# A change to a kernel

A Trainium2 kernel in raw Bass. Each change is traced through the code before it is run; then its result is given, and at the end why.

## The inputs

From the reference program:

~~~python
D_MODEL = 1024
BATCH = 1
SEQ = 512
DEPTH = 2
N_MIXERS = 2
N_LAYERS_A = (DEPTH + 1) // 2
N_LAYERS_B = DEPTH // 2
MLA_HEADS = 8
QK_NOPE = 128
QK_ROPE = 64
V_DIM = 128
Q_LORA = 384
KV_LORA = 256
ROPE_THETA = 10000.0
SWA_HEADS = 16
SWA_KV_HEADS = 4
SWA_HEAD_DIM = 64
WINDOW = 128
D_FF = 4 * D_MODEL
BLOCK_Q = 128
EPS = 1e-6
DEPTH_2 = 1
HEAD_DIM = 64
HEADS_PER_GROUP = 4
DILATED_GROUPS = ((128, 1), (512, 4), (2048, 16))
N_GROUPS = len(DILATED_GROUPS)
N_ATTN_HEADS = N_GROUPS * HEADS_PER_GROUP
ATTN_WIDTH = N_ATTN_HEADS * HEAD_DIM
ATTN_OUT_WIDTH = HEADS_PER_GROUP * HEAD_DIM
ROT_DIM = HEAD_DIM // 4
ROPE_THETA_2 = 500000.0
BLOCK = 128
POOL_WINDOWS = (2, 4, 8, 16)
POOL_GROUP_WIDTH = 128
POOL_WIDTH = len(POOL_WINDOWS) * POOL_GROUP_WIDTH
N_BRANCHES = 2
IN_WIDTH = 3 * ATTN_WIDTH + POOL_WIDTH + N_BRANCHES * D_MODEL
D_FF_2 = 2816
RMS_EPS = 1e-6
_drawn_inputs = setup_inputs
def setup_inputs(seed=0):
    out = dict(first_inputs(seed))
    for name, value in second_inputs(seed + 1).items():
        if name != "x":
            out[name + "_2"] = value
    return out
def setup_inputs(seed=0):
    import zlib
    import numpy as np
    out = dict(_drawn_inputs(seed))
    spreads = {}
    factors = {'g_mix': 5.706,
     'mla_g_q': 8.0,
     'mla_g_kv': 8.0,
     'swa_b_qkv': 8.0,
     'swa_sinks': 15.22,
     'swa_b_o': 8.0,
     'ffn1_norm_2': 6.457,
     'mix_norm_2': 6.213,
     'pool_scale_2': 18.306,
     'ffn2_norm_2': 25.495,
     'final_norm_2': 7.423}
    for name, (base, spread) in spreads.items():
        noise = np.random.default_rng([zlib.crc32(name.encode()), seed]).standard_normal(out[name].shape)
        drawn = base * np.exp(spread * noise) if base else spread * noise
        out[name] = __import__('jax').numpy.asarray(drawn.astype(out[name].dtype))
    for name, factor in factors.items():
        out[name] = (out[name] * factor).astype(out[name].dtype)
    return out
~~~

## The kernel

This version passes the check below. Parts that the changes do not touch are left out, as marked.

~~~python
import concourse.bass as bass
from concourse import mybir
from contextlib import ExitStack
S = 512
D = 1024
F32 = mybir.dt.float32
F32R = mybir.dt.float32r
I32 = mybir.dt.int32
ALU = mybir.AluOpType
ACT = mybir.ActivationFunctionType
AX = mybir.AxisListType
EPS = 1e-6
KB = 1024
NRAW = 3
NW = 3
NTMP = 6
def flat(w):
    if w is None:
        return []
    if isinstance(w, tuple) and w and isinstance(w[0], str):
        return [w]
    return [t for x in w for t in flat(x)]
class Queues:
    def __init__(self):
        self.q = {e: [] for e in ("sp", "act", "dve", "pool", "pe")}
        self.n = {}
    def _add(self, eng, sem, by, fn, waits):
        tok = None
        if sem is not None:
            self.n[sem] = self.n.get(sem, 0) + by
            tok = (sem, self.n[sem])
        self.q[eng].append((flat(waits), fn, sem, by))
        return tok
    def act(self, fn, *waits):
        return self._add("act", "act", 1, fn, waits)
    def dve(self, fn, *waits):
        return self._add("dve", "dve", 1, fn, waits)
    def pe(self, fn, *waits, sig=False):
        return self._add("pe", "pe" if sig else None, 1, fn, waits)
    def dma(self, sem, out, in_, *waits):
        return self._add("sp", sem, 16, lambda e: e.dma_start(out, in_), waits)
    def play(self, eng, engine, sems):
        seen = {}
        for waits, fn, sem, by in self.q[eng]:
            for s, v in waits:
                if seen.get(s, 0) < v:
                    engine.wait_ge(sems[s], v)
                    seen[s] = v
            ins = fn(engine)
            if sem is not None:
                ins.then_inc(sems[sem], by)
class Ring:
    def __init__(self, n):
        self.n, self.at, self.rel = n, 0, [None] * n
    def take(self):
        i = self.at % self.n
        self.at += 1
        return i
def bass_two_blocks(nc, A, out):
    Q = Queues()
    act, dve, pe, dma = Q.act, Q.dve, Q.pe, Q.dma
    ctx = ExitStack()
    with ctx:
        base = -(-nc.sbuf_base // 64) * 64
        at = [base]
        def place(nbytes):
            o = at[0]
            at[0] += nbytes
            return o
        names = [0]
        def sb(shape, dt, offset):
            names[0] += 1
            return nc.alloc_sbuf_tensor_at(f"t{names[0]}", shape, dt, offset=offset)
        o_raw = place(NRAW * 8 * KB)
        o_hi = place(NW * 8 * KB)
        o_lo = place(NW * 8 * KB)
        o_x = place(16 * KB)
        o_h = place(32 * KB)
        AR = place(64 * KB)
        o_tmp = place(NTMP * 2 * KB)
        o_r = place(2 * KB)
        o_ssq = place(2 * KB)
        o_acc = place(4 * KB)
        o_c = place(3 * 512)
        o_v = place(107 * 4 + 96 * 4 + 20)
        o_mod = place(2 * 48 * 4)
        o_gs = place(4 * 8 * 4)
        o_st = place(4 * 64 * 4)
        assert at[0] <= nc.sbuf_usable_end, at[0]
        RAW = [sb([128, 2048], F32, o_raw + i * 8 * KB) for i in range(NRAW)]
        WHI = [sb([128, 2048], F32R, o_hi + i * 8 * KB) for i in range(NW)]
        WLO = [sb([128, 2048], F32R, o_lo + i * 8 * KB) for i in range(NW)]
        X = sb([128, 8, S], F32, o_x)
        HHI = sb([128, 8, S], F32R, o_h)
        HLO = sb([128, 8, S], F32R, o_h + 16 * KB)
        TMP = [sb([128, S], F32, o_tmp + i * 2 * KB) for i in range(NTMP)]
        RT = sb([128, S], F32, o_r)
        SSQ = sb([128, S], F32, o_ssq)
        ACC = sb([128, D], F32, o_acc)
        CONST = sb([128, 3, 128], F32, o_c)
        ident, ones, rot = CONST[:, 0, :], CONST[:, 1, :], CONST[:, 2, :]
        VEC = sb([128, 107 + 96 + 5], F32, o_v)
        MOD = sb([128, 2, 48], F32, o_mod)
        GS = sb([128, 4, 8], F32, o_gs)
        ST = sb([128, 256], F32, o_st)
        PS = ctx.enter_context(nc.psum_tensor("PS", [128, 8, 512], F32))
        tmps = Ring(NTMP)
        banks = Ring(8)
        V1 = sb([107, 128], F32, AR + 16 * KB)
        V2 = sb([96, 128], F32, AR + 17 * KB)
        XIN = sb([128, 4, D], F32, AR)
        COS = sb([128, S], F32, AR + 60 * KB)
        SIN = sb([128, S], F32, AR + 62 * KB)
        POS = sb([128, S], I32, AR + 20 * KB)
        PA = sb([128, S], F32, AR + 22 * KB)
        PB = sb([128, S], F32, AR + 24 * KB)
        PC = sb([128, S], F32, AR + 26 * KB)
        PD = sb([128, S], F32, AR + 28 * KB)
        rows = {}
        r = 0
        t_vec = None
        for name, ap, k in (
            ("c", A["c"].rearrange("b (j p) -> (b j) p", p=128), 8),
            ("g_mix", A["g_mix"].rearrange("l (j p) -> (l j) p", p=128), 16),
            ("g_mlp", A["g_mlp"].rearrange("l (j p) -> (l j) p", p=128), 16),
            ("g_q", A["mla_g_q"].rearrange("l (j p) -> (l j) p", p=128), 3),
            ("g_kv", A["mla_g_kv"].rearrange("l (j p) -> (l j) p", p=128), 2),
            ("g_final", A["g_final"].rearrange("(j p) -> j p", p=128), 8),
            ("ffn1_norm", A["ffn1_norm_2"].rearrange("l (j p) -> (l j) p", p=128), 8),
            ("mix_norm", A["mix_norm_2"].rearrange("l (j p) -> (l j) p", p=128), 8),
            ("ffn2_norm", A["ffn2_norm_2"].rearrange("l (j p) -> (l j) p", p=128), 8),
            ("final_norm", A["final_norm_2"].rearrange("(j p) -> j p", p=128), 8),
            ("pool_scale", A["pool_scale_2"].rearrange("l (j p) -> (l j) p", p=128), 4),
            ("bq0", A["swa_b_qkv"][:, 0:512].rearrange("l (e j d) -> (l j) e d", e=2, d=64), 4),
            ("bq1", A["swa_b_qkv"][:, 512:1024].rearrange("l (e j d) -> (l j) e d", e=2, d=64), 4),
            ("bk", A["swa_b_qkv"][:, 1024:1280].rearrange("l (j p) -> (l j) p", p=128), 2),
            ("b_o", A["swa_b_o"].rearrange("l (j p) -> (l j) p", p=128), 8),
# ... lines 138 to 147 left out
        t_vec = dma("vec", VEC[:, 203:204], A["k_invf"])
        t_vec = dma("vec", POS[:, :], A["positions"].to_broadcast([128, S]))
        t_x = dma("x", XIN[:, :, :], A["x"].rearrange("b (t p) d -> p (b t) d", p=128))
        def col(name, j=0, k=1):
            return VEC[:, rows[name] + j:rows[name] + j + k]
        def bada(l, v):
            return VEC[:, 107 + l * 48 + v * 8:107 + l * 48 + v * 8 + 8]
# ... lines 155 to 161 left out
        SC = sb([128, 8], F32, AR + 18 * KB)
        CC = sb([128, 8], F32, AR + 19 * KB)
        SILU = sb([128, 8], F32, o_st)
        t = act(lambda e: e.activation(SC[:, :], col("c", 0, 8), ACT.Exp, scale=-1.0), t_v1)
        t = dve(lambda e: e.tensor_scalar(CC[:, :], SC[:, :], 1.0, None, ALU.add), t)
        t = dve(lambda e: e.reciprocal(SC[:, :], CC[:, :]), t)
        SILUC = VEC[:, rows["c"]:rows["c"] + 8]
# ... lines 169 to 177 left out
        def weight(name, ap, kt, ncol, parts=None):
            plan.append(dict(kind="w", name=name, ap=ap, kt=kt, nc=ncol, parts=parts))
        def ada(l, v):
            w = A["w_ada"][l].rearrange("(k p) n -> p k n", p=128)
            for u in range(4):
                plan.append(dict(kind="a", l=l, v=v, u=u, kt=2, nc=D,
                                 ap=w[:, 2 * u:2 * u + 2, v * D:(v + 1) * D]))
        def load():
            it = plan[state["loaded"]]
            state["loaded"] += 1
            i = raw_ring.take()
            it["raw"] = i
            n = it["kt"] * it["nc"]
            it["rawv"] = RAW[i][:, 0:n].rearrange("p (k n) -> p k n", k=it["kt"])
            it["landed"] = dma(f"raw{i}", it["rawv"], it["ap"], raw_ring.rel[i])
        def finish_mod(l, v, t_acc):
# ... lines 194 to 199 left out
            dst = MOD[:, l, v * 8:v * 8 + 8]
            t = dve(lambda e: e.tensor_tensor(dst, PS[:, b, 0:8], bada(l, v), ALU.add), t, t_cols)
            banks.rel[b] = t
            if v in (1, 4):
                which = 2 * l + (v == 4)
                g = col("g_mix" if v == 1 else "g_mlp", 8 * l, 8)
                t = dve(lambda e: e.scalar_tensor_tensor(GS[:, which, :], dst, 1.0, g, ALU.add, ALU.mult), t)
            mod_tok[(l, v)] = t
        def split():
# ... lines 209 to 211 left out
            if it["kind"] == "a":
                t = it.get("prev")
                for kk in range(2):
# ... lines 215 to 221 left out
                    else:
                        t = dve(lambda e, kk=kk, c=c: e.scalar_tensor_tensor(ACC[:, :], raw[:, kk, :], c, ACC[:, :],
                                                                             ALU.mult, ALU.add),
                                it["landed"], state["acc"])
                    state["acc"] = t
# ... lines 227 to 229 left out
            else:
# ... lines 231 to 239 left out
                for dst, src in parts:
                    th.append(act(lambda e, d=dst(hi), s=src(raw): e.activation(d, s, ACT.Copy),
                                  it["landed"], w_ring.rel[i]))
                for (dst, src), t in zip(parts, th):
                    tl.append(dve(lambda e, d=dst(lo), h=dst(hi), s=src(raw):
                                  e.tensor_tensor(d, s, h.bitcast(F32), ALU.subtract), it["landed"], t))
                it["ready"] = [th[-1], tl[-1]]
                raw_ring.rel[it["raw"]] = [th[-1], tl[-1]]
# ... lines 248 to 266 left out
        def done(it, t):
            w_ring.rel[it["slot"]] = t
            while late:
                late.pop(0)()
# ... lines 271 to 287 left out
        def uq_nope(w):
            return w[:, :, 0:256].rearrange("p k (h c) -> p k h c", h=2)
        def uq_rope(w):
            return w[:, :, 256:384].rearrange("p k (h c) -> p k h c", h=2)
# ... lines 292 to 298 left out
        def square(name, w, cols=2, per=512, ks=(4, 4), k0=0):
            for n in range(cols):
                k = k0
                for kt in ks:
                    weight(name, w[:, k:k + kt, n * per:(n + 1) * per], kt, per)
                    k += kt
# ... lines 305 to 309 left out
            def up(q):
                square(f"up{l}", w1[:, :, 1024 * q:1024 * q + 1024])
            def down(q):
                square(f"down{l}", w2, k0=8 * q)
# ... lines 314 to 324 left out
        def pairs(h):
            return (lambda w: w.rearrange("p k (j e d) -> p k j e d", e=2, d=64)[:, :, :, h, :],
                    lambda w: w[:, :, 256 * h:256 * h + 256].rearrange("p k (j d) -> p k j d", d=64))
# ... lines 328 to 335 left out
            def up(blk):
                for g in ((0, 4), (4, 8), (8, 11))[blk:blk + 1]:
                    for c in range(*g):
                        weight("w1", w1[:, :, 256 * c:256 * c + 256], 8, 256)
                        weight("w3", w3[:, :, 256 * c:256 * c + 256], 8, 256)
            def down(blk):
                square("w2", w2, ks=((4, 4), (4, 4), (3, 3))[blk], k0=8 * blk)
# ... lines 343 to 360 left out
        for _ in range(NRAW):
            load()
        def mm3(o, wh, wl, xh, xl, first, last, waits, sig):
            pe(lambda e: e.matmul(o, wh, xh, start=first, stop=False), waits)
            pe(lambda e: e.matmul(o, wh, xl, start=False, stop=False))
            return pe(lambda e: e.matmul(o, wl, xh, start=False, stop=last), sig=sig)
# ... lines 367 to 395 left out
        def take_tmp():
            for _ in range(NTMP):
                i = tmps.take()
                if tmps.rel[i] != "held":
                    break
            rel, tmps.rel[i] = tmps.rel[i], "held"
            assert rel != "held"
            return i, TMP[i], rel
        def sumsq(j, src, t):
            if j == 0:
                sumsq.t = act(lambda e: e.activation(SSQ[:, :], src, ACT.Square), t, ssq_rel[0])
            else:
                i, tm, rel = take_tmp()
                ts = act(lambda e: e.activation(tm[:, :], src, ACT.Square), t, rel)
                sumsq.t = dve(lambda e: e.tensor_tensor(SSQ[:, :], SSQ[:, :], tm[:, :], ALU.add), ts, sumsq.t)
                tmps.rel[i] = sumsq.t
        def rstd(n):
# ... lines 413 to 416 left out
            i, tm, rel = take_tmp()
            t = dve(lambda e: e.tensor_scalar(tm[:, :], PS[:, b, :], 1.0 / n, EPS, ALU.mult, ALU.add), t, rel)
            banks.rel[b] = t
            j, tm2, rel = take_tmp()
# ... lines 421 to 425 left out
        def normed(n, src, src_tok, gain, shift, hi, lo, t_r, after):
            toks = [None] * n
            held = {}
            for j in range(n + 1):
                if j < n:
# ... lines 431 to 433 left out
                    if shift is None:
                        th = act(lambda e, j=j, tm=tm: e.activation(hi(j), tm[:, :], ACT.Copy), t, after)
                    else:
                        th = act(lambda e, j=j, tm=tm: e.activation(hi(j), tm[:, :], ACT.Identity, bias=shift(j)), t,
                                 after)
                    held[j] = (i, tm, t, th)
                    r_rel[0] = t
                if j >= 1:
                    p = j - 1
                    i, tm, t, th = held.pop(p)
                    if shift is None:
                        tl = dve(lambda e, p=p, tm=tm: e.tensor_tensor(lo(p), tm[:, :], hi(p).bitcast(F32),
                                                                       ALU.subtract), t, th, after)
                    else:
                        tl = dve(lambda e, p=p, tm=tm: e.scalar_tensor_tensor(lo(p), tm[:, :], shift(p),
                                                                              hi(p).bitcast(F32), ALU.add,
                                                                              ALU.subtract), t, th, after)
                    tmps.rel[i] = [th, tl]
                    toks[p] = [th, tl]
            return toks
        def modulation(l, v):
            while not ((l, v) in mod_tok and (l, v + 1) in mod_tok):
                if late:
                    late.pop(0)()
                else:
                    split()
        def norm_x(gain, shift):
            t_r = rstd(D)
            h_tok[:] = normed(8, lambda j: X[:, j, :], x_tok, gain, shift,
                              lambda j: HHI[:, j, :], lambda j: HLO[:, j, :], t_r, h_rel[0])
        def hx(k, n):
            return HHI[:, k, :], HLO[:, k, :], h_tok[k]
        def hx_tok(k, n):
            return HHI[:, k, n * 128:(n + 1) * 128], HLO[:, k, n * 128:(n + 1) * 128], h_tok[k]
        def two_parts(hi, lo, src, t, *after):
            th = act(lambda e: e.activation(hi, src, ACT.Copy), t, after)
            tl = dve(lambda e: e.tensor_tensor(lo, src, hi.bitcast(F32), ALU.subtract), t, th, after)
            return [th, tl]
        def add_x(j, b, scale, t, t_scale, stats=True):
            t = dve(lambda e: e.scalar_tensor_tensor(X[:, j, :], PS[:, b, :], scale, X[:, j, :], ALU.mult, ALU.add),
                    t, x_tok[j], t_scale)
            x_tok[j] = [t]
            if stats:
                sumsq(j, X[:, j, :], t)
            return t
        four = [(0, 128), (128, 128), (256, 128), (384, 128)]
        def rotated(dst, b, t, cosv, sinv, rotm, t_tab, after):
            i, tm, rel = take_tmp()
            ta = act(lambda e: e.activation(tm[:, :], PS[:, b, :], ACT.Copy), t, rel)
            b2 = banks.take()
            tp = pe(lambda e: e.matmul(PS[:, b2, :], rotm, tm[:, :], start=True, stop=True), ta, banks.rel[b2], t_tab,
                    sig=True)
            i2, tm2, rel2 = take_tmp()
            t1 = dve(lambda e: e.tensor_tensor(dst, tm[:, :], cosv, ALU.mult), ta, t_tab, after)
            t2 = dve(lambda e: e.tensor_tensor(tm2[:, :], PS[:, b2, :], sinv, ALU.mult), tp, rel2, t_tab)
            banks.rel[b2] = t2
            t3 = dve(lambda e: e.tensor_tensor(dst, dst, tm2[:, :], ALU.add), t1, t2)
            tmps.rel[i] = [tp, t1]
            tmps.rel[i2] = t3
            return ta, t3
        for j in range(8):
            b = banks.take()
            for t4 in range(4):
                t = pe(lambda e, j=j, b=b, t4=t4: e.transpose(PS[:, b, t4 * 128:(t4 + 1) * 128],
                                                              XIN[:, t4, j * 128:(j + 1) * 128], ident),
                       t_x, t_vec, banks.rel[b] if t4 == 0 else None, sig=(t4 == 3))
            t = act(lambda e, j=j, b=b: e.activation(X[:, j, :], PS[:, b, :], ACT.Copy), t)
            banks.rel[b] = t
            x_tok[j] = [t]
            sumsq(j, X[:, j, :], t)
        TWO_PI = 6.283185307179586
        C1, C2 = 6.28125, 0.0019350051879882812
        C3 = TWO_PI - C1 - C2
        MAGIC = 12582912.0
        t = dve(lambda e: e.tensor_copy(PA[:, :], POS[:, :]), t_vec)
        t_ang = dve(lambda e: e.tensor_scalar(PB[:, :], PA[:, :], invf, None, ALU.mult), t)
        t_tab = []
        for dst, quarter in ((SIN, 0.0), (COS, 0.25)):
            t = dve(lambda e, quarter=quarter: e.tensor_scalar(PC[:, :], PB[:, :], 1.0 / TWO_PI, quarter, ALU.mult,
                                                               ALU.add), t_ang, t_tab)
            t = dve(lambda e: e.tensor_scalar(PD[:, :], PC[:, :], MAGIC, None, ALU.add), t)
            t = dve(lambda e: e.tensor_scalar(PC[:, :], PD[:, :], MAGIC, None, ALU.subtract), t)
            t = dve(lambda e: e.scalar_tensor_tensor(PD[:, :], PC[:, :], -C1, PB[:, :], ALU.mult, ALU.add), t)
            t = dve(lambda e: e.scalar_tensor_tensor(PA[:, :], PC[:, :], -C2, PD[:, :], ALU.mult, ALU.add), t)
            t = dve(lambda e: e.scalar_tensor_tensor(PD[:, :], PC[:, :], -C3, PA[:, :], ALU.mult, ALU.add), t)
            t = dve(lambda e, quarter=quarter: e.tensor_scalar(PA[:, :], PD[:, :], quarter * TWO_PI, 3.1415925,
                                                               ALU.add, ALU.min), t)
            t = dve(lambda e: e.tensor_scalar(PD[:, :], PA[:, :], -3.1415925, None, ALU.max), t)
            t_tab = [act(lambda e, dst=dst: e.activation(dst[:, :], PD[:, :], ACT.Sin), t)]
        CMASK = sb([128, 128], F32, AR + 32 * KB)
        t_mask = dma("mask0", CMASK[:, :], A["k_causal"])
        modulation(0, 0)
        norm_x(lambda j: GS[:, 0, j:j + 1], lambda j: MOD[:, 0, j:j + 1])
        CQH = sb([128, 3, S], F32R, AR + 33 * KB)
        CQL = sb([128, 3, S], F32R, AR + 39 * KB)
        CKH = sb([128, 2, S], F32R, AR + 45 * KB)
        CKL = sb([128, 2, S], F32R, AR + 49 * KB)
        KR = sb([128, S], F32, AR + 53 * KB)
        QN = sb([128, 8, S], F32, AR)
        QR = sb([128, 4, S], F32, AR + 16 * KB)
        PBUF = [sb([128, 1280], F32, AR + 24 * KB), sb([128, 1280], F32, AR + 55 * KB)]
        KN = sb([128, 8, S], F32, o_h)
        VV = sb([128, 8, 4, 128], F32, o_h + 16 * KB)
        def low_rank(name, outs, n, gain, hi, lo, width, extra=None):
            held = []
            def evac(m, b, t):
                if m >= n:
                    return extra(b, t)
                i, tm, rel = take_tmp()
                t = act(lambda e: e.activation(tm[:, :], PS[:, b, :], ACT.Copy), t, rel)
                held.append((i, tm, t))
                sumsq(m, tm[:, :], t)
                return t
            linear(name, 2, outs, hx, evac)
            t_r = rstd(width)
            toks = []
            for j, (i, tm, t) in enumerate(held):
                t1 = dve(lambda e, j=j, tm=tm: e.scalar_tensor_tensor(tm[:, :], tm[:, :], gain(j), RT[:, :], ALU.mult,
                                                                      ALU.mult), t, t_r, sumsq.t)
                r_rel[0] = t1
                tt = two_parts(hi[:, j, :], lo[:, j, :], tm[:, :], t1)
                tmps.rel[i] = tt
                toks.append(tt)
            return toks
        cq_tok = low_rank("dq", [(0, 128), (128, 128), (256, 128)], 3, lambda j: col("g_q", j), CQH, CQL, 384)
        kr = {}
        def kr_evac(b, t):
            ta, kr["t"] = rotated(KR[:, :], b, t, COS[:, :], SIN[:, :], rot, t_tab, None)
            return ta
        ck_tok = low_rank("dkv", [(0, 128), (128, 128), (256, 128)], 2, lambda j: col("g_kv", j), CKH, CKL, 256,
                          kr_evac)
        h_free = Q.n["pe"]
        qn_tok, qr_tok = {}, {}
        for p in range(4):
            def evac(n, b, t, p=p):
                if n < 2:
                    h = 2 * p + n
                    t = act(lambda e: e.activation(QN[:, h, :], PS[:, b, :], ACT.Copy), t)
                    qn_tok[h] = t
                    return t
                ta, qr_tok[p] = rotated(QR[:, p, :], b, t, COS[:, :], SIN[:, :], rot, t_tab, None)
                return ta
            linear("uq", 1, [(0, 128), (128, 128), (256, 128)],
                   lambda k, n: (CQH[:, k, :], CQL[:, k, :], cq_tok[k]), evac)
        kn_tok, vv_tok = {}, {}
        for hb in range(2):
            it = use("ukv")
            for hh in range(4):
                h = 4 * hb + hh
                b = banks.take()
                for k in range(2):
                    t = mm3(PS[:, b, :], it["hi"][:, k, 256 * hh:256 * hh + 128],
                            it["lo"][:, k, 256 * hh:256 * hh + 128], CKH[:, k, :], CKL[:, k, :], k == 0, k == 1,
                            [it["ready"], ck_tok[k], banks.rel[b] if k == 0 else None], k == 1)
                t = act(lambda e, h=h, b=b: e.activation(KN[:, h, :], PS[:, b, :], ACT.Copy), t)
                banks.rel[b] = t
                kn_tok[h] = t
            vh = it["hi"].rearrange("p k (h c) -> p k h c", c=256)
            vl = it["lo"].rearrange("p k (h c) -> p k h c", c=256)
            for t4 in range(4):
                b = banks.take()
                ts = slice(t4 * 128, t4 * 128 + 128)
                o = PS[:, b, :].rearrange("p (h c) -> p h c", c=128)
                for k in range(2):
                    t = mm3(o, CKH[:, k, ts], CKL[:, k, ts], vh[:, k, :, 128:256], vl[:, k, :, 128:256],
                            k == 0, k == 1, [banks.rel[b] if k == 0 else None], k == 1)
                tv = dve(lambda e, hb=hb, t4=t4, o=o: e.tensor_copy(VV[:, 4 * hb:4 * hb + 4, t4, :], o), t)
# ... lines 601 to 603 left out
        MSCALE = 192.0 ** -0.5
        SPOS = {0: (1, 0), 1: (2, 0), 2: (1, 128), 3: (0, 0)}
        POFF = [0, 128, 384, 768]
# ... lines 607 to 610 left out
        def m_scores(h):
            off = 64 * (h % 2)
            toks = {}
            for i in (0, 2, 1, 3):
# ... lines 615 to 620 left out
                toks[i] = pe(lambda e, o=o, qs=qs, w=w: e.matmul(o, QR[off:off + 64, h // 2, qs], KR[off:off + 64, 0:w],
                                                                 start=False, stop=True),
                             qr_tok[h // 2], kr["t"], sig=True)
            st = ST[:, 16 * h:16 * h + 16]
            tm = {}
            for i in (0, 2, 1, 3):
                bk, c = SPOS[i]
                d = PS[:, bk, c + 128 * i:c + 128 * i + 128]
                tm[i] = dve(lambda e, d=d: e.tensor_tensor(d, d, CMASK[:, :], ALU.add), toks[0 if i == 2 else i],
                            toks[2] if i == 0 else toks[i], t_mask)
            tx = []
            for i in (0, 2, 1, 3):
                bk, c = SPOS[i]
                s = PS[:, bk, c:c + 128 * (i + 1)]
                tx.append(dve(lambda e, s=s, i=i: e.tensor_reduce(st[:, i:i + 1], s, AX.X, ALU.max), tm[i]))
            tn = dve(lambda e: e.tensor_scalar(st[:, 4:8], st[:, 0:4], -MSCALE, None, ALU.mult), tx)
            P = PBUF[h % 2]
            te = {}
            for i in (0, 2, 1, 3):
                bk, c = SPOS[i]
                w = 128 * (i + 1)
                te[i] = act(lambda e, i=i, bk=bk, c=c, w=w: e.activation(
                    P[:, POFF[i]:POFF[i] + w], PS[:, bk, c:c + w], ACT.Exp, bias=st[:, 4 + i:5 + i], scale=MSCALE,
                    accum_out=st[:, 8 + i:9 + i]), tn, p_rel[h % 2])
            free[0], free[1], free[2] = te[3], [te[0], te[2]], te[1]
            tr = dve(lambda e: e.reciprocal(st[:, 12:16], st[:, 8:12]), list(te.values()))
# ... lines 647 to 652 left out
        def m_values(h):
            P = PBUF[h % 2]
# ... lines 655 to 666 left out
            for bk, n, tok, on in ((3, 512, tl[0], act), (4, 512, tl[3], dve), (5, 256, tl[2], act)):
                i, tm, rel = take_tmp()
                if on is act:
                    t = act(lambda e, bk=bk, n=n, tm=tm: e.activation(tm[:, 0:n], PS[:, bk, 0:n], ACT.Copy), tok, rel)
                else:
                    t = dve(lambda e, bk=bk, n=n, tm=tm: e.tensor_copy(tm[:, 0:n], PS[:, bk, 0:n]), tok, rel)
# ... lines 673 to 694 left out
        def ox(k, n):
            return HHI[:, k, :], HLO[:, k, :], o_tok[k]
# ... lines 697 to 700 left out
        HID = [[sb([128, 8, S], F32R, AR + (2 * i + k) * 16 * KB) for k in range(2)] for i in range(2)]
# ... lines 702 to 708 left out
                    def evac(n, b, t, n2=n2):
                        j = 4 * n2 + n
                        i, tm, rel = take_tmp()
                        ta = act(lambda e: e.activation(tm[:, :], PS[:, b, :], ACT.Relu), t, rel)
                        i2, tm2, rel2 = take_tmp()
                        td = dve(lambda e: e.tensor_tensor(tm2[:, :], tm[:, :], tm[:, :], ALU.mult), ta, rel2)
                        tmps.rel[i] = td
                        tt = two_parts(hi[:, j, :], lo[:, j, :], tm2[:, :], td, hid_rel[q % 2])
                        tmps.rel[i2] = tt
                        hid_tok[q % 2][j] = tt
                        return ta
                    linear(f"up{l}", 2, list(four), hx, evac)
            def down(q):
                hi, lo = HID[q % 2]
                for n2 in range(2):
                    linear(f"down{l}", 2, list(four), lambda k, n: (hi[:, k, :], lo[:, k, :], hid_tok[q % 2][k]),
                           lambda n, b, t: add_x(4 * n2 + n, b, MOD[:, l, 40 + 4 * n2 + n:41 + 4 * n2 + n], t,
                                                 mod_tok[(l, 5)], q == 3))
                hid_rel[q % 2] = ("pe", Q.n["pe"])
# ... lines 728 to 734 left out
        def mod_norm(l, part):
            v = 3 * part
            modulation(l, v)
            norm_x(lambda j: GS[:, 2 * l + part, j:j + 1], lambda j: MOD[:, l, 8 * v + j:8 * v + j + 1])
        def now(eng):
            return (eng, Q.n[eng])
# ... lines 741 to 744 left out
        SQ = sb([128, 8, S], F32, AR)
        SK = sb([128, 2, S], F32, AR + 16 * KB)
        SV = sb([128, 4, 256], F32, AR + 20 * KB)
        DIST = sb([128, 1024], F32, AR + 24 * KB)
        SB2 = [sb([128, 4, 256], F32, AR + 28 * KB), sb([128, 4, 256], F32, AR + 32 * KB)]
        PT2 = [sb([128, 1024], F32, AR + 36 * KB), sb([128, 1024], F32, AR + 40 * KB)]
        BV = sb([128, 256], F32, AR + 44 * KB)
        SINK = sb([128, 16], F32, AR + 45 * KB)
        t_swa = dma("swa", DIST[:, :], A["k_dist"], t_arena)
        t_swa = dma("swa", BV[:, :], A["swa_b_qkv"][:, 1280:1536].to_broadcast([128, 256]))
        t_swa = dma("swa", SINK[:, :], A["swa_sinks"].to_broadcast([128, 16]))
        sq_tok, sk_tok, sv_tok = {}, {}, {}
        for n2 in range(2):
            def evac(n, b, t, n2=n2):
                j = 4 * n2 + n
                sq_tok[j] = act(lambda e: e.activation(SQ[:, j, :], PS[:, b, :], ACT.Identity, bias=col("bq0", j)), t,
                                t_arena)
                return sq_tok[j]
            linear("qkv", 2, list(four), hx, evac)
        ia, ib = use("qkv"), use("qkv")
        for n in range(2):
            b = banks.take()
            for k in range(8):
                it = (ia, ib)[k // 4]
                cs = slice(128 * n, 128 * n + 128)
                t = mm3(PS[:, b, :], it["hi"][:, k % 4, cs], it["lo"][:, k % 4, cs], HHI[:, k, :], HLO[:, k, :],
                        k == 0, k == 7, [it["ready"], h_tok[k], banks.rel[b] if k == 0 else None], k == 7)
            sk_tok[n] = act(lambda e, n=n, b=b: e.activation(SK[:, n, :], PS[:, b, :], ACT.Identity, bias=col("bk", n)),
                            t, t_arena)
            banks.rel[b] = sk_tok[n]
        for t4 in range(4):
            b = banks.take()
            ts = slice(128 * t4, 128 * t4 + 128)
            for k in range(8):
                it = (ia, ib)[k // 4]
                t = mm3(PS[:, b, 0:256], HHI[:, k, ts], HLO[:, k, ts], it["hi"][:, k % 4, 256:512],
                        it["lo"][:, k % 4, 256:512], k == 0, k == 7, [banks.rel[b] if k == 0 else None], k == 7)
            sv_tok[t4] = dve(lambda e, t4=t4, b=b: e.tensor_tensor(SV[:, t4, :], PS[:, b, 0:256], BV[:, :], ALU.add), t,
                             t_swa, t_arena)
            banks.rel[b] = sv_tok[t4]
# ... lines 785 to 791 left out
        def s_scores(h):
# ... lines 793 to 797 left out
            for n in range(4):
                ks = slice(128 * max(n - 1, 0), 128 * max(n - 1, 0) + 256)
                o = PS[:, bk + n // 2, 256 * (n % 2):256 * (n % 2) + 256]
                qs = slice(128 * n, 128 * n + 128)
# ... lines 802 to 805 left out
            B = SB2[h % 2]
            st = ST[:, 16 * (h % 16):16 * (h % 16) + 16]
            t = dve(lambda e: e.scalar_tensor_tensor(B.rearrange("p n k -> p (n k)"), DIST[:, :], -8.0 * slope,
                                                     PS[:, bk:bk + 2, :].rearrange("p n k -> p (n k)"), ALU.mult,
                                                     ALU.add), t, t_swa, sb_rel[h % 2])
            free[bk] = free[bk + 1] = t
            t = dve(lambda e: e.tensor_reduce(st[:, 0:4], B[:, :, :], AX.X, ALU.max), t)
            t = dve(lambda e: e.tensor_scalar(st[:, 4:8], st[:, 0:4], 0.125, SINK[:, h:h + 1], ALU.mult, ALU.max), t)
            t = dve(lambda e: e.tensor_scalar(st[:, 0:4], st[:, 4:8], -1.0, None, ALU.mult), t)
            te = []
            for n in range(4):
                te.append(act(lambda e, n=n: e.activation(B[:, n, :], B[:, n, :], ACT.Exp, bias=st[:, n:n + 1],
                                                          scale=0.125, accum_out=st[:, 8 + n:9 + n]), t))
            te.append(act(lambda e: e.activation(st[:, 12:16], st[:, 0:4], ACT.Exp, bias=SINK[:, h:h + 1]), t))
            t = dve(lambda e: e.tensor_tensor(st[:, 4:8], st[:, 8:12], st[:, 12:16], ALU.add), te)
            t = dve(lambda e: e.reciprocal(st[:, 0:4], st[:, 4:8]), t)
            soft2[h] = dve(lambda e: e.tensor_tensor(B[:, :, :], B[:, :, :],
                                                     st[:, 0:4].unsqueeze(2).to_broadcast([128, 4, 256]), ALU.mult), t)
        def s_values(h):
            B, P = SB2[h % 2], PT2[h % 2]
# ... lines 826 to 832 left out
            ps = PS[:, 4:6, :].rearrange("p n k -> p (n k)")
            t = act(lambda e: e.activation(P[:, 128:1024], ps[:, 128:1024], ACT.Copy), t, pt_rel[h % 2])
            free[4] = free[5] = t
            ob, off = 6 + (h // 2) % 2, 64 * (h % 2)
# ... lines 837 to 855 left out
        GB = sb([128, 8], F32, AR + 46 * KB)
        t_gb = dve(lambda e: e.tensor_tensor(GB[:, :], MOD[:, 1, 16:24], col("b_o", 0, 8), ALU.mult), mod_tok[(1, 2)],
                   t_cols, t_arena)
        for n2 in range(2):
            def evac(n, b, t, n2=n2):
                j = 4 * n2 + n
                i, tm, rel = take_tmp()
                t = dve(lambda e: e.tensor_scalar(tm[:, :], PS[:, b, :], MOD[:, 1, 16 + j:17 + j], GB[:, j:j + 1],
                                                  ALU.mult, ALU.add), t, rel, t_gb)
                t2 = dve(lambda e: e.tensor_tensor(X[:, j, :], X[:, j, :], tm[:, :], ALU.add), t, x_tok[j])
                tmps.rel[i] = t2
                x_tok[j] = [t2]
                sumsq(j, X[:, j, :], t2)
                return t
# ... lines 870 to 873 left out
        def norm_in_place(gain):
            t_r = rstd(D)
            for j in range(8):
                t = dve(lambda e, j=j: e.scalar_tensor_tensor(X[:, j, :], X[:, j, :], gain(j), RT[:, :], ALU.mult,
                                                              ALU.mult), t_r, x_tok[j], sumsq.t)
                r_rel[0] = t
                x_tok[j] = [t]
            for j in range(8):
                sumsq(j, X[:, j, :], x_tok[j])
# ... lines 883 to 915 left out
            def down(blk):
                hi, lo = HID[blk % 2]
                for n2 in range(2):
                    linear("w2", 2, list(four), lambda k, n: (hi[:, k, :], lo[:, k, :], hid_tok[blk % 2][k]),
                           lambda n, b, t: add_x(4 * n2 + n, b, 0.5, t, None, blk == 2))
                hid_rel[blk % 2] = now("pe")
# ... lines 922 to 931 left out
        DQ = sb([128, 12, S], F32, AR)
        DV = sb([128, 4, 768], F32, AR + 24 * KB)
        DM = sb([128, 10, 128], F32, AR + 36 * KB)
        SB3 = [sb([128, 1280], F32, AR + 41 * KB), sb([128, 1280], F32, AR + 46 * KB)]
        PT3 = [sb([128, 1280], F32, AR + 51 * KB), sb([128, 1280], F32, AR + 56 * KB)]
        DCOS = sb([128, S], F32, AR + 51 * KB)
        DSIN = sb([128, S], F32, AR + 53 * KB)
        DROT = sb([128, 128], F32, AR + 55 * KB)
        OHI = sb([128, 2, S], F32R, AR)
        OLO = sb([128, 2, S], F32R, AR + 4 * KB)
# ... lines 942 to 947 left out
            def evac(n, b, t, n3=n3):
                j = 4 * n3 + n
                ta, dq_tok[j] = rotated(DQ[:, j, :], b, t, DCOS[:, :], DSIN[:, :], DROT[:, :], t_dm, t_arena)
                return ta
            linear("qk", 2, list(four), hx, evac)
        dv_tok = {}
        def v_evac(c, w):
            def evac(n, b, t):
                tv = act(lambda e: e.activation(DV[:, n, c:c + w], PS[:, b, 0:w], ACT.Copy), t, t_arena)
                dv_tok.setdefault(n, []).append(tv)
                return tv
            return evac
# ... lines 960 to 965 left out
        SALL = PS[:, 0:3, :].rearrange("p n k -> p (n k)")
        TALL = PS[:, 3:6, :].rearrange("p n k -> p (n k)")
        def blocks(i):
            out = [(0, kb) for kb in ((i - 1, i) if i else (0,))]
            return out + [(1, kb) for kb in range(i + 1)] + [(2, kb) for kb in range(i + 1)]
        def d_scores(s):
# ... lines 972 to 986 left out
            B = SB3[s % 2]
            st = ST[:, 4 * s:4 * s + 4]
            g0 = 2 if i else 1
            tm = []
            for c, n, m0 in ((0, g0, 2 - g0), (g0, i + 1, 5 - i), (g0 + i + 1, i + 1, 9 - i)):
                tm.append(dve(lambda e, c=c, n=n, m0=m0: e.tensor_tensor(
                    B[:, 128 * c:128 * (c + n)], SALL[:, 128 * c:128 * (c + n)],
                    DM[:, m0:m0 + n, :].rearrange("p n k -> p (n k)"), ALU.add), t, t_dm, sb3_rel[s % 2]))
            free[0] = free[1] = free[2] = tm[-1]
            w = 128 * len(bl)
            t = dve(lambda e: e.tensor_reduce(st[:, 0:1], B[:, 0:w], AX.X, ALU.max), tm)
            t = dve(lambda e: e.tensor_scalar(st[:, 1:2], st[:, 0:1], -0.125, None, ALU.mult), t)
            t = act(lambda e: e.activation(B[:, 0:w], B[:, 0:w], ACT.Exp, bias=st[:, 1:2], scale=0.125,
                                           accum_out=st[:, 2:3]), t)
            t = dve(lambda e: e.reciprocal(st[:, 3:4], st[:, 2:3]), t)
            soft3[s] = dve(lambda e: e.tensor_scalar(B[:, 0:w], B[:, 0:w], st[:, 3:4], None, ALU.mult), t)
        do_tok = [None, None]
        def d_values(s):
# ... lines 1005 to 1007 left out
            B, P = SB3[s % 2], PT3[s % 2]
# ... lines 1009 to 1012 left out
            sb3_rel[s % 2] = t
            t = act(lambda e: e.activation(P[:, 0:128 * n], TALL[:, 0:128 * n], ACT.Copy), t, pt3_rel[s % 2])
            free[3] = t
            ob = 6 + j // 2
# ... lines 1017 to 1036 left out
        PZ = sb([128, 2, 16 + S], F32, AR + 40 * KB)
        CNT = sb([128, 4, S], F32, AR + 46 * KB)
        DH = sb([128, 4, S], F32R, AR + 8 * KB)
        DL = sb([128, 4, S], F32R, AR + 16 * KB)
        YH = sb([128, 4, S], F32R, AR + 24 * KB)
        YL = sb([128, 4, S], F32R, AR + 32 * KB)
        t_cnt = dma("cnt", CNT[:, :, :], A["k_cnt"].to_broadcast([128, 4, S]), t_arena)
        t_z = dve(lambda e: e.memset(PZ[:, :, 0:16], 0.0), t_arena)
        d_tok = {}
        pz_rel = [None, None]
        def pz_evac(n, b, t):
            i, tm, rel = take_tmp()
            p0 = act(lambda e: e.activation(tm[:, :], PS[:, b, :], ACT.Copy), t, rel)
            cur = act(lambda e: e.activation(PZ[:, 0, 16:16 + S], PS[:, b, :], ACT.Copy), t, pz_rel, t_arena)
            for step in range(n + 1):
                w = 1 << step
                src, dst = step % 2, 1 - step % 2
                cur = dve(lambda e, w=w, src=src, dst=dst: e.tensor_tensor(
                    PZ[:, dst, 16:16 + S], PZ[:, src, 16:16 + S], PZ[:, src, 16 - w:16 - w + S], ALU.add), cur, t_z,
                    pz_rel)
            fin = (n + 1) % 2
# ... lines 1058 to 1060 left out
            pz_rel[0] = t1
            t2 = dve(lambda e: e.tensor_tensor(tm2[:, :], tm2[:, :], tm[:, :], ALU.subtract), t1, p0)
            tmps.rel[i] = t2
            d_tok[n] = two_parts(DH[:, n, :], DL[:, n, :], tm2[:, :], t2, t_arena)
# ... lines 1065 to 1077 left out
            y_tok[g] = two_parts(YH[:, g, :], YL[:, g, :], tm[:, :], t1, t_arena)
            tmps.rel[i] = y_tok[g]
        done(it, t)
        t_pool = [now("pe"), now("dve"), now("act")]
        MO = [8, 10, 12, 14, 16, 18, 20, 22, 40, 42, 44, 46, 48, 50, 52, 54]
        MH = [sb([128, S], F32R, AR + MO[j] * KB) for j in range(8)]
        ML = [sb([128, S], F32R, AR + MO[8 + j] * KB) for j in range(8)]
        GA = [sb([128, S], F32, AR + (56 + 2 * n) * KB) for n in range(4)]
        ga_rel = [None] * 4
        m_tok = {}
        for n2 in range(2):
            g_tok, a_tok = {}, {}
            def ga_evac(n, b, t):
                g_tok[n] = act(lambda e: e.activation(GA[n][:, :], PS[:, b, :], ACT.Sigmoid), t, t_pool, ga_rel[n])
                return g_tok[n]
            def ba_evac(n, b, t):
                a_tok[n] = dve(lambda e: e.tensor_tensor(GA[n][:, :], GA[n][:, :], PS[:, b, :], ALU.mult), t, g_tok[n])
                return a_tok[n]
            linear("ga", 2, list(four), hx, ga_evac)
            linear("ba", 1, list(four), lambda k, n: (OHI[:, k, :], OLO[:, k, :], do_tok[k]), ba_evac)
            gp = {}
            def gp_evac(n, b, t):
                i, tm, rel = take_tmp()
                ta = act(lambda e: e.activation(tm[:, :], PS[:, b, :], ACT.Sigmoid), t, rel)
                gp[n] = (i, tm, ta)
                return ta
            def bp_evac(n, b, t, n2=n2):
                j = 4 * n2 + n
                i, tm, ta = gp[n]
                t1 = dve(lambda e: e.tensor_tensor(tm[:, :], tm[:, :], PS[:, b, :], ALU.mult), t, ta)
                t2 = dve(lambda e: e.tensor_tensor(tm[:, :], tm[:, :], GA[n][:, :], ALU.add), t1, a_tok[n])
                ga_rel[n] = t2
                m_tok[j] = two_parts(MH[j][:, :], ML[j][:, :], tm[:, :], t2, t_pool)
                tmps.rel[i] = m_tok[j]
                return t1
            linear("gp", 2, list(four), hx, gp_evac)
            linear("bp", 1, list(four), lambda k, n: (YH[:, k, :], YL[:, k, :], y_tok[k]), bp_evac)
        h_rel[0] = now("pe")
        for n2 in range(2):
            linear("out", 2, list(four), lambda k, n: (MH[k][:, :], ML[k][:, :], m_tok[k]),
                   lambda n, b, t: add_x(4 * n2 + n, b, 1.0, t, None))
        glu(lambda j: col("ffn2_norm", j))
        t_arena = [now("pe"), now("dve"), now("act")]
        OUT = sb([128, 4, D], F32, AR)
        t_r = rstd(D)
        t_o = []
        for j in range(8):
            i, tm, rel = take_tmp()
            t = dve(lambda e, j=j, tm=tm: e.scalar_tensor_tensor(tm[:, :], X[:, j, :], col("final_norm", j), RT[:, :],
                                                                 ALU.mult, ALU.mult), t_r, rel, x_tok[j])
            b = banks.take()
            for t4 in range(4):
                t = pe(lambda e, b=b, t4=t4, tm=tm: e.transpose(PS[:, b, t4 * 128:t4 * 128 + 128],
                                                                tm[:, t4 * 128:t4 * 128 + 128], ident),
                       t, banks.rel[b], sig=(t4 == 3)) or t
            tmps.rel[i] = t
            t = act(lambda e, j=j, b=b: e.activation(OUT[:, :, 128 * j:128 * j + 128],
                                                     PS[:, b, :].rearrange("p (t c) -> p t c", t=4), ACT.Copy), t,
                    t_arena)
            banks.rel[b] = t
            t_o.append(t)
        t_out = dma("out", out.rearrange("b (t p) d -> p (b t) d", p=128), OUT[:, :, :], t_o)
        assert state["split"] == len(plan) and not late
        sems = {s: ctx.enter_context(nc.semaphore(f"s_{s}")) for s in Q.n}
        block = ctx.enter_context(nc.Block())
        @block.sync
        def _(e):
            Q.play("sp", e, sems)
            e.wait_ge(sems[t_out[0]], t_out[1])
        @block.scalar
        def _(e):
            Q.play("act", e, sems)
        @block.vector
        def _(e):
            Q.play("dve", e, sems)
        @block.tensor
        def _(e):
            Q.play("pe", e, sems)
_INS = ['x', 'c', 'positions', 'w_ada', 'b_ada', 'g_mix', 'g_mlp', 'mla_w_dq', 'mla_g_q', 'mla_w_uq', 'mla_w_dkv',
        'mla_g_kv', 'mla_w_ukv', 'mla_w_o', 'swa_w_qkv', 'swa_b_qkv', 'swa_sinks', 'swa_w_o', 'swa_b_o', 'w_ff1',
        'w_ff2', 'g_final', 'ffn1_norm_2', 'ffn1_w1_2', 'ffn1_w3_2', 'ffn1_w2_2', 'mix_norm_2', 'w_in_2',
        'w_branch_attn_2', 'w_branch_pool_2', 'pool_w_2', 'pool_scale_2', 'w_out_2', 'ffn2_norm_2', 'ffn2_w1_2',
        'ffn2_w3_2', 'ffn2_w2_2', 'final_norm_2']
def shape_constants():
    import numpy as np
    f = np.float32
    NEG = f(-2.0e38)
    p = np.arange(128)
    q, k = p[:, None], p[None, :]
    ident = np.eye(128, dtype=f)
    rot = np.zeros((128, 128), f)
    drot = np.zeros((128, 128), f)
    for m in range(128):
        d = m % 64
        rot[m + 32 if d < 32 else m - 32, m] = -1.0 if d < 32 else 1.0
        if d < 8:
            drot[m + 8, m] = -1.0
        elif d < 16:
            drot[m - 8, m] = 1.0
    causal = np.where(k <= q, f(0), NEG).astype(f)
    invf = (f(10000.0) ** (-np.arange(32, dtype=f) / f(32))).astype(f)[p % 32][:, None]
    BIG = f(1.0e37)
    own = np.where(k <= q, q - k, BIG).astype(f)
    prev = np.where(q + 128 - k < 128, q + 128 - k, BIG).astype(f)
    pair = np.concatenate([prev, own], 1)
    first = np.concatenate([own, np.full((128, 128), BIG, f)], 1)
    dist = np.concatenate([first, pair, pair, pair], 1)
    def mask(ok):
        return np.where(ok, f(0), NEG).astype(f)
    m4, m16 = (q - k) % 4 == 0, (q - k) % 16 == 0
    low = k <= q
    dil = np.stack([mask(k >= q), mask(low)] + [mask(m4)] * 3 + [mask(m4 & low)] + [mask(m16)] * 3
                   + [mask(m16 & low)], 1)
    inv = (f(500000.0) ** (-np.arange(0, 16, 2, dtype=f) / f(16))).astype(f)
    ang = (np.arange(512, dtype=f)[None, :] * inv[:, None]).astype(f)
    dcos, dsin = np.ones((128, 512), f), np.zeros((128, 512), f)
    for m in range(128):
        if m % 64 < 16:
            dcos[m] = np.cos(ang[m % 8])
            dsin[m] = np.sin(ang[m % 8])
    cnt = np.stack([f(1) / np.minimum(np.arange(1, 513), w).astype(f) for w in (2, 4, 8, 16)])[None]
    return {"k_const": np.stack([ident, np.ones((128, 128), f), rot], 1), "k_causal": causal, "k_invf": invf,
            "k_dist": dist, "k_dil": dil, "k_dcos": dcos, "k_dsin": dsin, "k_drot": drot, "k_cnt": cnt.astype(f)}
def kernel(**inputs):
    import numpy as _np
    import concourse.bacc as _bacc
    from concourse import mybir as _mybir
    from concourse.bass_utils import run_bass_kernel_spmd as _run
    nc = _bacc.Bacc("TRN2", target_bir_lowering=False, num_devices=1)
    arrays, aps = {}, {}
    given = {name: _np.ascontiguousarray(inputs[name]) for name in _INS}
    for name, a in {**given, **shape_constants()}.items():
        a = _np.ascontiguousarray(a)
        arrays[f"in_{name}_dram"] = a
        aps[name] = nc.dram_tensor(f"in_{name}_dram", a.shape, _mybir.dt.from_np(a.dtype), kind="ExternalInput").ap()
    out = nc.dram_tensor("out_0_dram", (1, 512, 1024), _mybir.dt.from_np(_np.dtype("float32")),
                         kind="ExternalOutput").ap()
    bass_two_blocks(nc, aps, out)
    r = _run(nc, [arrays], core_ids=[0])
    return r.results[0]["out_0_dram"]
~~~

## The check

Each version is built for the chip and then run in the instruction-level simulator with its race detector on. The run must end, and the outputs must be finite and agree with the reference within bounds. A version can fail by a data race, a semaphore race, a deadlock, NaN or inf, wrong values, a read of memory that it has not written, or a refusal by the build. The simulator fills memory that was never written with NaN and refuses most reads of bytes that still belong to an earlier tile. The race detector takes semaphore waits and drains, with what follows from them, as order. Queue order serves between TensorE's matmuls and transposes, except in the row-tile case below; on another engine it does not order a compute instruction's write after an earlier compute instruction's read, whatever the distance. It also counts as data races, when nothing orders them, two engines on one PSUM bank and 32-partition quadrant, reads included; two matmuls from different row tiles of one tiling mode into one bank and quadrant; and two Pool instructions in which different Q7 cores both read or both write the same 16 partitions, the cores being counted from each operand's start partition. A wait on an engine's compute instruction covers its earlier compute instructions. Most reads of SBUF or PSUM bytes last written under another tensor's name are refused, padding included.

## Change 1, to the kernel above

~~~diff
--- before.py
+++ after.py
@@ -59,6 +59,8 @@
 def bass_two_blocks(nc, A, out):
     Q = Queues()
     act, dve, pe, dma = Q.act, Q.dve, Q.pe, Q.dma
+    def pool(fn, *w):
+        return Q._add('pool', 'pool', 1, fn, w)
     ctx = ExitStack()
     with ctx:
         base = -(-nc.sbuf_base // 64) * 64
@@ -522,6 +524,14 @@
             t_tab = [act(lambda e, dst=dst: e.activation(dst[:, :], PD[:, :], ACT.Sin), t)]
         CMASK = sb([128, 128], F32, AR + 32 * KB)
         t_mask = dma("mask0", CMASK[:, :], A["k_causal"])
+        t_q = dve(lambda e: e.tensor_tensor_reduce(out=PD[:, 0:128], in0=CMASK[:, :], in1=CMASK[:, :], scale=1.0, scalar=-3e38, op0=ALU.add, op1=ALU.max, accum_out=ST[:, 250:251]), t_mask, t_tab)
+        t_q = dve(lambda e: e.tensor_tensor_reduce(out=PD[:, 128:256], in0=CMASK[:, :], in1=ST[:, 250:251].to_broadcast([128, 128]), scale=1.0, scalar=ST[:, 250:251], op0=ALU.add, op1=ALU.max, accum_out=ST[:, 251:252]), t_q)
+        t_q = act(lambda e: e.activation(PD[64:128, 0:128], PD[0:64, 128:256], ACT.Copy), t_q)
+        t_q = act(lambda e: e.activation(PD[0:64, 0:128], PD[64:128, 0:128], ACT.Identity, bias=ST[64:128, 251:252]), t_q)
+        t_q = dve(lambda e: e.scalar_tensor_tensor(PD[64:128, 256:384], PD[0:64, 0:128], ST[0:64, 251:252], PD[0:64, 128:256], ALU.add, ALU.subtract), t_q)
+        t_q = pool(lambda e: e.tensor_scalar(PD[:, 128:256], CMASK[:, :], -2.0, None, ALU.mult), t_q)
+        t_q = Q._add("pool", "maskp", 16, lambda e: e.dma_start(PD[:, 128:256], A["k_causal"]), flat(t_q))
+        t_q = Q._add("pool", "maskp", 16, lambda e: e.dma_start(PD[:, 256:384], A["k_causal"]), flat(t_q))
         modulation(0, 0)
         norm_x(lambda j: GS[:, 0, j:j + 1], lambda j: MOD[:, 0, j:j + 1])
         CQH = sb([128, 3, S], F32R, AR + 33 * KB)
@@ -1150,6 +1160,9 @@
         @block.vector
         def _(e):
             Q.play("dve", e, sems)
+        @block.gpsimd
+        def _(e):
+            Q.play("pool", e, sems)
         @block.tensor
         def _(e):
             Q.play("pe", e, sems)
~~~

### Trace

1. The hunks in diff order.
- Hunk 1 adds a helper `pool(fn, *w)` that queues on `"pool"` and counts on semaphore `pool`, by 1.
- Hunk 2 adds eight instructions after the `CMASK` load. They touch `CMASK`, `PD` (AR+28 KB, 2 KiB per partition) and `ST[:, 250:252]`. Two `tensor_tensor_reduce` and one `scalar_tensor_tensor` run on DVE, two `activation` on ACT, and one `tensor_scalar` plus two DMAs on Pool. The DMAs count on the new semaphore `maskp`, by 16.
- Hunk 3 plays the Pool queue in a `@block.gpsimd` body.

2. Helper and playback. `self.q` already has the key `"pool"`, and `_add` returns `(sem, count)`. `flat(t_q)` returns a list holding one token, and `flat(waits)` flattens it again. `sems` is built from `Q.n`, so `pool` and `maskp` both exist. Semaphore `pool` gets one increment and `maskp` gets two of 16. The second DMA waits for `maskp` >= 16 before it is issued, so it cannot contribute to that wait. No mixed increments meet a wait.

3. First DVE instruction: are its inputs ready? `t_mask` covers the DMA into `CMASK[:, :]`, which has 128 columns and is written whole. `t_tab` holds the token of the last `Sin`, the last reader of `PD`. The output `PD[:, 0:128]` therefore follows that read. `ST[:, 250:251]` is beyond the `SILU` bytes (columns 0 to 7), and `ST` has 256 columns. Ordering is sound here.

4. Values of that instruction. The file has `NEG = f(-2.0e38)` and `causal = np.where(k <= q, f(0), NEG)`. With `in0` and `in1` both `CMASK` and `op0=ALU.add`, an element with k > q becomes -2.0e38 + -2.0e38 = -4.0e38. Does that fit in fp32? The largest finite magnitude is about 3.403e38. DVE computes in fp32, and `PD` is F32, so the stored value is -inf. Row 0 has 127 such elements, row 64 has 63 and row 127 has none. In total 8128 elements of `PD[:, 0:128]` become -inf. `scale=1.0` does not shrink them.

5. The accumulator of that instruction. The max starts at -3e38, which is finite. Every row has k = 0 <= q with the value 0, so `ST[:, 250:251]` is 0 on every partition. The infinity remains in `PD` and does not reach `ST`.

6. Second DVE instruction. It waits for the first, which supplies `ST[:, 250:251]` as both a broadcast operand and the initial scalar. Sums are -2.0e38 + 0 or 0 + 0, all finite. `PD[:, 128:256]` becomes a copy of the mask and `ST[:, 251:252]` becomes 0. Both tensor inputs start at partition 0, so no quadrant mismatch arises. The form of `tensor_tensor_reduce` with a pointer `scalar` is not ruled on by the Trainium skill; a [P, 1] scalar operand in general is allowed on DVE.

7. The two activations. The first copies finite mask rows from `PD[0:64, 128:256]` to partitions 64 to 127 of columns 0 to 127, replacing the infinities there. The second reads those rows with bias `ST[64:128, 251:252]` = 0, input and bias both starting at 64, and writes `PD[0:64, 0:128]`. It waits on the first through its token. After it every -inf of step 4 has been overwritten, so none remains for a later reader. The infinity was nevertheless produced and stored.

8. The `scalar_tensor_tensor`. `PD[0:64, 0:128]` equals `PD[0:64, 128:256]`, so (in0 + 0) - in1 is 0. Output is `PD[64:128, 256:384]`, written fresh. The tensor inputs and scalar all start at partition 0. The wait on ACT is present, so this one closes.

9. Pool `tensor_scalar`. Operands are SBUF, legal for Pool, which has no PSUM access. `CMASK` is covered transitively by `t_mask`. The arithmetic is -2.0e38 * -2.0 = +4.0e38, again beyond fp32, so `PD[:, 128:256]` receives +inf for k > q. That is a second overflow. The first DMA waits for `pool` >= 1 and then overwrites those columns with the finite mask.

10. Who is ordered after the Pool work? The final `t_q` is not consumed: `modulation(0, 0)` and `norm_x` take no such token. Nothing printed outside the hunk waits on `pool` or `maskp`, and the unchanged code has neither semaphore name, so its left-out lines cannot hold those tokens.

11. Do the `PD` bytes get reused? `PBUF[0]` is `sb([128, 1280], F32, AR + 24 * KB)`, spanning AR+24 KB to AR+29 KB. `PD[:, 128:256]` spans AR+28.5 KB to AR+29 KB, which is `PBUF[0]` columns 1152 to 1279. In `m_scores(0)` the trip i = 3 has `POFF[3]` = 768 and w = 512, so the `Exp` writes columns 768 to 1279. It waits on `tn`, a chain of DVE, PE and ACT work. None follows the Pool `tensor_scalar` or the first `maskp` DMA. That is an unordered write against a write, on every schedule, even if the DMA has landed long before in time. The second DMA, on AR+29 KB to AR+29.5 KB, lies outside `PBUF[0]`, but it too overlaps the later `HID` tiles with no wait.

12. `ST` reuse. `s_scores(15)` writes `ST[:, 248:252]` through `accum_out`. The added readers of columns 250 and 251 are DVE and ACT instructions, the last of them DVE. The long DVE-to-ACT chain before `s_scores(15)` covers them, so no fault is there.

13. Weighing. Two faults stand. The -inf of step 4 comes from the first added instruction, on input-independent constants, and the +inf of step 9 repeats it. The race of step 11 is equally certain, but its second access is the softmax of head 0, after modulation, norm and projections. The reported class then turns on whether non-finite values on the way are stopped; the listed failures name them. If the intermediate infinities are tolerated, they are overwritten before any use and the data race is what remains. The forecast is an infinity at the first `tensor_tensor_reduce`, with the `PD`/`PBUF[0]` data race as the runner-up.

Verdict before the run: it produces NaN or inf (chance of passing: 3 in 100).

### Result

The version failed with a data race.

~~~text
RaceCondition: Single-core race (core 0)
WRITE(t48_96) without proper synchronization with prior op WRITE(t36_84) that updates s_maskp to 16, but this WRITE only waited on s_maskp >= 0. The prior op is SDMA packets on SWDGE queue 0 (qPoolDynamic) engines 0,1,2,3,4,5,6,7,8,9,10,11,12,13,14,15 (#0 on engine 0).
Prior Instruction I-6072 :  PL DMACopy wait:S[s_pool]>=1 out=[dt.float32@t36_84_set+128:[[512, 128], [1, 128]]] in=[dt.float32@in_k_causal_dram_set:[[128, 128], [1, 128]]] queue=qPoolDynamic mode=Copy oob_is_err=True cce_op=AluOpType.bypass single_packet=False ant_dge_precooked=False  update:S[s_maskp]+=16
Current Instruction I-1031 : ACT Activation out=[dt.float32@t48_96_set+768:[[1280, 128], [1, 512]], dt.float32@t26_74_set+11:[[256, 128], [1, 1]]] in=[dt.float32@PS_set:[[4096, 128], [1, 512]], dt.float32@t26_74_set+7:[[256, 128], [1, 1]], 0.07216878364870322, 0] func=ActivationFunctionType.Exp  update:S[s_act]++1
~~~

## Trying a fix

Step 11: `t36_84` at +128 is `PD[:, 128:256]` under DMA I-6072; `t48_96` at +768 is `PBUF[0]` under I-1031, the i = 3 `Exp`, which waited for `s_maskp` 0. It needs the final `t_q`, 32, also covering the second DMA before `HID`.

~~~diff
--- before.py
+++ after.py
@@ -652,5 +652,5 @@
                 te[i] = act(lambda e, i=i, bk=bk, c=c, w=w: e.activation(
                     P[:, POFF[i]:POFF[i] + w], PS[:, bk, c:c + w], ACT.Exp, bias=st[:, 4 + i:5 + i], scale=MSCALE,
-                    accum_out=st[:, 8 + i:9 + i]), tn, p_rel[h % 2])
+                    accum_out=st[:, 8 + i:9 + i]), tn, p_rel[h % 2], t_q)
             free[0], free[1], free[2] = te[3], [te[0], te[2]], te[1]
             tr = dve(lambda e: e.reciprocal(st[:, 12:16], st[:, 8:12]), list(te.values()))
~~~

The first `Exp` on ACT now waits for `maskp` at 32, which follows both DMAs and the Pool read of `CMASK`. Later work on those bytes follows that ACT queue. No new tile or increment arises, and Pool waits only on earlier work, so a deadlock is not expected. The remaining risk is a left-out rebinding of `t_q`, or the check objecting to the overwritten infinities, which the first run did not report. Chance of passing: 88 in 100.

The patched version passed the check.

The run confirms that the wait closes the race and that no other fault shows; it was not run on a chip. The patch cures the fault and keeps all of the change. It orders all of head 0's exponentials after both DMAs, although on `PBUF[0]` only the i = 3 `Exp` meets these bytes, and only those of the first DMA. "The first `Exp` on ACT now waits" is false: the `Exp` into `SC` is earlier and does not wait. The patch rests on left-out lines in that none of them may rebind `t_q` before `m_scores` runs; they are not printed.

## Why change 1 failed

The rule is the check's own: a DMA's write and another engine's write to the same bytes need an order made of waits or drains. Before the change no Pool queue was played, and `PD` had only DVE writers, and DVE and ACT's `Sin` as readers, all on the chain to the scores. The Trainium skill's DMA page says the same of a chip: only the full completion count shows that data has landed. A late DMA would overwrite probabilities, and no wait excludes it.

The trace in hindsight. Step 13 went wrong, not the search: step 11 had the pair exactly. Step 13 then ranked "an infinity at the first `tensor_tensor_reduce`" above it, assuming without support that a stored infinity ends the run.

The check asks that outputs be finite. Steps 7 and 9 had already shown that each overflowed element is overwritten before any instruction reads it, so no infinity could reach `out` except through the race itself, in which the Pool `tensor_scalar` also takes part. That was reason enough to put the certain race first.

The other fault the trace named, the sums to -4.0e38 and the product +4.0e38, stands unchanged in the patched version, which passed. It is therefore no failure under this check. Whether the simulator really held infinities in those bytes is not shown.

The other counts hold on recounting: 8128 masked elements, and offsets 28.5 KB and 1152. The later `HID` overlap in step 11 is also real; the same wait in the patched version orders it.

To carry over. When a change adds reads or writes on a queue nothing else waits for, follow their tokens to the next access that conflicts on those bytes, under whatever tile name. Rank an overflow that DVE or Pool writes to scratch, as here, below a certain race if every overflowed element is overwritten before it is read.
